# A change to a kernel

A Trainium2 kernel in raw Bass. Each change is traced through the code before it is run; then its result is given, and at the end why.

## The inputs

From the reference program:

~~~python
D_MODEL = 1024
BATCH = 1
SEQ = 512
DEPTH = 2
N_MIXERS = 2
N_RWKV_LAYERS = (DEPTH + 1) // 2
N_ATTN_LAYERS = DEPTH // 2
RWKV_HEAD_SIZE = 64
RWKV_HEADS = D_MODEL // RWKV_HEAD_SIZE
RWKV_DECAY_LORA = max(32, int(round(1.8 * D_MODEL ** 0.5 / 32)) * 32)
RWKV_AAA_LORA = max(32, int(round(1.8 * D_MODEL ** 0.5 / 32)) * 32)
RWKV_MV_LORA = max(32, int(round(1.3 * D_MODEL ** 0.5 / 32)) * 32)
RWKV_GATE_LORA = max(32, int(round(0.6 * D_MODEL ** 0.8 / 32)) * 32)
RWKV_LN_EPS = 64e-5
ATTN_HEAD_DIM = 64
ATTN_HEADS = D_MODEL // ATTN_HEAD_DIM
DILATION_PAIRS = ((128, 1), (512, 4), (2048, 16))
N_GROUPS = len(DILATION_PAIRS)
BAND_BLOCK = max(w // d for w, d in DILATION_PAIRS)
NUM_BUCKETS = 32
MAX_DISTANCE = max(w for w, _ in DILATION_PAIRS)
NEG_INF = -1e30
D_FF = -(-8 * D_MODEL // (3 * 256)) * 256
RMS_EPS = 1e-6
kernel_name = "hybrid_rwkv7_dilated_attn_trunk"
~~~

The reference program's inputs, by name, type and shape:

~~~text
x: float32 [1, 512, 1024]
mix_norm: float32 [2, 1024]
ffn_norm: float32 [2, 1024]
ffn_w_in: float32 [2, 1024, 5632]
ffn_w_out: float32 [2, 2816, 1024]
rwkv_mu: float32 [1, 6, 1024]
rwkv_w_rkv: float32 [1, 3, 1024, 1024]
rwkv_w0: float32 [1, 1024]
rwkv_w1: float32 [1, 1024, 64]
rwkv_w2: float32 [1, 64, 1024]
rwkv_a0: float32 [1, 1024]
rwkv_a1: float32 [1, 1024, 64]
rwkv_a2: float32 [1, 64, 1024]
rwkv_v0: float32 [0, 1024]
rwkv_v1: float32 [0, 1024, 32]
rwkv_v2: float32 [0, 32, 1024]
rwkv_g1: float32 [1, 1024, 160]
rwkv_g2: float32 [1, 160, 1024]
rwkv_k_k: float32 [1, 1024]
rwkv_k_a: float32 [1, 1024]
rwkv_r_k: float32 [1, 1024]
rwkv_ln_w: float32 [1, 1024]
rwkv_ln_b: float32 [1, 1024]
rwkv_w_o: float32 [1, 1024, 1024]
attn_w_qkv: float32 [1, 1024, 9216]
attn_q_gain: float32 [1, 3, 64]
attn_k_gain: float32 [1, 3, 64]
attn_w_o: float32 [1, 1024, 1024]
rel_bias: float32 [32, 48]
~~~

## The kernel

This version passes the check below. Parts that the changes do not touch are left out, as marked.

~~~python
import math
from contextlib import ExitStack
import numpy as np
import concourse.bass as bass
from concourse import mybir
F32 = mybir.dt.float32
F32R = mybir.dt.float32r
ALU = mybir.AluOpType
ACT = mybir.ActivationFunctionType
P = 128
S = 512
D = 1024
KC = D // P
HD = 64
NHP = D // P
# ... lines 16 to 18 left out
F = 2816
FC = F // P
LORA = 64
GLORA = 160
KAPPA = math.exp(-0.5)
NEG = -1e30
RAW = 2
PAN = 3
# ... lines 27 to 33 stand in the diff
PAN_IN0 = PAN_WO0 + KC
PAN_OUT0 = PAN_IN0 + 2 * FC
PAN_QKV = PAN_OUT0 + FC
PAN_WO1 = PAN_QKV + 9 * NHP
# ... lines 38 to 50 stand in the diff
N_LEV = 6
C_HALF = C_LEV + (N_LEV - 1) * CH
C_RESET = C_HALF + CH
C_OH = C_RESET + 512
N_CONST = C_OH + 3 * 384
def shape_constants():
    c = np.zeros((P, N_CONST), np.float32)
    i = np.arange(P)
    same = lambda m: (i[:, None] // m) == (i[None, :] // m)
    c[:, C_ID:C_ID + P] = np.eye(P)
    c[:, C_ONES:C_ONES + P] = 1.0
    c[:, C_HEAD:C_HEAD + P] = same(HD)
    c[:, C_MEAN:C_MEAN + P] = same(HD) / float(HD)
    row, col = (i % CH)[:, None], np.arange(CH)[None, :]
    c[:, C_SCORE:C_SCORE + CH] = -1.0 * (row < col)
    c[:, C_SCORE + CH:C_SCORE + P] = row <= col
    for e in range(2):
        flipped = (col % 2 == 1) & (row == col - 1)
        plain = (row % 2 == 1) & (col == row - 1)
        c[:, C_FIRST + e * CH:C_FIRST + (e + 1) * CH] = -1.0 * np.where((i // CH == e)[:, None], flipped, plain)
# ... lines 71 to 75 left out
    c[:, C_RESET:C_RESET + S] = (np.arange(S) % CH != 0)[None, :]
    u = np.arange(384)
    for g in range(3):
# ... lines 79 to 86 left out
        far = np.maximum(dist, 1).astype(np.float32)
        large = 16 + (np.log(far / np.float32(16)) / np.float32(math.log(2048 / 16)) * np.float32(16)).astype(np.int32)
        bucket = np.where(dist < 16, dist, np.minimum(large, 31))
        at = C_OH + g * 384
# ... lines 91 to 98 left out
O_RAW = 0
O_WHI = O_RAW + RAW * 1024
O_WLO = O_WHI + PAN * 1024
O_CON = O_WLO + PAN * 1024
O_PV = O_CON + 512
N_PV = len(VECS) * KC + 6 + 5
O_SM = O_PV + 160
O_RSTD = O_SM + 96
O_X = O_RSTD + S
O_A = O_X + KC * S
O_B = O_A + 2 * KC * S
TOTAL = 53120
K_EPS, K_LNEPS, K_KKB, K_ONE, K_ZERO = range(len(VECS) * KC + 6, N_PV)
O_TW = O_B
O_TA = O_TW + S
O_TG = O_TA + S
O_C1 = O_TG + 2 * S
O_H = O_C1
O_XX = O_H + (KC + 1) * S
O_XM = O_XX + KC * S
O_TMP = O_XM + 4 * KC * S
N_TMP = 3
O_OH = O_XM + 3 * KC * S
O_REL = O_OH + 3 * 384
# ... lines 123 to 127 left out
O_LWG = O_LWA + 2 * 2 * P
# ... lines 129 to 155 left out
O_YC = O_Y + S
O_KIN = O_YC + S
# ... lines 158 to 183 left out
F_CUTS = (0, O_A, O_C1, O_EP, O_VTOK, TOTAL)
R_CUTS = (0, O_A, O_C1, O_HD + 4 * S, O_HD + 37 * S, TOTAL)
def trunk(nc, xT, stream, lora_out, pvec, const, rel33, out):
    with ExitStack() as ctx:
# ... lines 188 to 195 left out
        def window(seen, off, n, lo, hi):
            for at, end, tensor in seen:
                if at <= off < end:
                    return tensor[lo:hi, off - at:off - at + n]
        as_f32, as_f32r = windows(F32, "f", F_CUTS), windows(F32R, "r", R_CUTS)
        ctx.enter_context(nc.sbuf_tensor("whole_map", [P, TOTAL], F32))
        banks = [ctx.enter_context(nc.psum_tensor(f"bank{i}", [P, 512], F32)) for i in range(8)]
# ... lines 203 to 209 left out
        def f(off, n=S, lo=0, hi=P):
            return window(as_f32, off, n, lo, hi)
        def r(off, n=S, lo=0, hi=P):
            return window(as_f32r, off, n, lo, hi)
        def rf(off, n=S, lo=0, hi=P):
            return r(off, n, lo, hi).bitcast(F32)
        def con(c, n=P, lo=0, hi=P):
            return f(O_CON + c, n, lo, hi)
        def vec(name, k, lo=0, hi=P):
            return f(O_PV + VECS.index(name) * KC + k, 1, lo, hi)
        def kol(c, lo=0, hi=P):
            return f(O_PV + c, 1, lo, hi)
        def xk(k):
            return f(O_X + k * S)
# ... lines 224 to 239 stand in the diff
        def vin(hp):
            return O_VIN + hp % 2 * S
        def proj_of_key(hp):
            return 2 * hp - 3
        def proj_of_value(hp):
            return 2 * hp - 2
        T_WO0 = PAN_PROJ
# ... lines 247 to 253 left out
        for chunks, tiles in ((KC, T_WO0), (KC, -N_PROJ), (KC, KC + 2 * FC), (FC, KC), (KC, T_OUT1 - T_QKV), (FC, KC)):
# ... lines 255 to 261 left out
        assert len(PANEL_AT) == N_PAN
# ... lines 263 to 266 left out
        SIDE = {0: [("w", 1), ("kk", 1), ("b_tr", 0), ("bonus", 1), ("akv", 0), ("mean", -1), ("var", -1),
                    ("first", 1), ("bsc", 1), ("ksc", 1), ("g", -1)],
                1: [("a", 1), ("v_tr", 0), ("a_tr", 0), ("k_tr", 0), ("akv", 0), ("first", 1), ("bsc", 1), ("ksc", 1)]}
# ... lines 270 to 297 left out
        NORM_ACC = [O_TMP + 2 * S] + [x + 5 * S for x in NORM_TMP]
        def p_of(t):
            if t < T_WO0:
                return t
            if t < T_OUT0:
                return t + N_PROJ
# ... lines 304 to 308 left out
        def full(eng, t):
            eng.wait_ge(s["dense"], TILE_AT[t])
        def freed(t):
            return s[f"tile_free{t % 2}"]
        block = ctx.enter_context(nc.Block())
        @block.sync
        def _(sp):
# ... lines 316 to 326 stand in the diff
                elif p >= RAW:
                    sp.wait_ge(s["dense"], PANEL_AT[p - RAW])
# ... lines 329 to 334 stand in the diff
                if hp >= 2:
                    sp.wait_ge(s["a_ps"], hp - 1)
                sp.dma_start(f(O_LWA + hp % 2 * 2 * P, 2 * P).rearrange("p (l n) -> p l n", l=2),
                             lora_out[:, 0:2, hp * P:(hp + 1) * P]).then_inc(s[f"lwa_in{hp % 2}"], 16)
            def output_gate_weights(hp):
                if hp >= 2:
                    sp.wait_ge(s["g_ps"], hp - 1)
                sp.dma_start(f(O_LWG + hp % 2 * 2 * P, 2 * P).rearrange("p (l n) -> p l n", l=2),
# ... lines 343 to 347 left out
            sp.wait_ge(s["bias_dma"], 48)
            for g in range(3):
                rows = bias_rows[g * 16 * 384:(g + 1) * 16 * 384]
                copies = bias_copies[g * 16 * P * 384:(g + 1) * 16 * P * 384]
                sp.dma_start(copies.rearrange("(h i u) -> h i u", h=16, i=P),
                             bass.AP(tensor=rows.tensor, offset=g * 16 * 384, ap=[[384, 16], [0, P], [1, 384]]))\
                    .then_inc(s["bias_rep"], 16)
            for k in range(-1, NHP - 1):
                if k + 3 < NHP:
                    gate_weights(k + 3)
                for p in (PAN_PROJ + 2 * (k + 2), PAN_PROJ + 2 * (k + 2) + 1):
                    if p < PAN_WO0 + RAW:
# ... lines 360 to 362 left out
            sp.wait_ge(s["dense"], PANEL_AT[PAN_PROJ + proj_of_value(NHP - 1)])
            for k in range(KC):
                sp.dma_start(xk(k), xT[k * P:(k + 1) * P, :]).then_inc(s["x_again"], 16)
            for p in range(PAN_WO0 + RAW, N_PAN):
                panel(p)
                hp, i = divmod(p - PAN_QKV, 9)
                if 0 <= hp < NHP and i in (7, 8):
                    h = i - 7
                    if hp == 0 and h == 0:
                        sp.wait_ge(s["bias_rep"], 48)
                        sp.wait_ge(s["hd_lo"], FC)
                        full(sp, T_QKV - 1)
                    if hp:
                        att_read(sp, 2 + h, (h, 3), hp - 1)
                    for g, at, width in ((0, 0, 2 * P), (1, 2 * P, P), (2, 3 * P, P)):
                        src = bass.AP(tensor=bias_copies.tensor, offset=(g * 16 + 2 * hp + h) * P * 384 + P - 1,
                                      ap=[[383, P], [1, width]])
                        sp.dma_start(f(O_BIAS + h * S + at, width), src).then_inc(s[f"bias_in{h}"], 16)
            out_k = out.rearrange("(k p) t -> k p t", p=P)
            for m in range(KC):
                sp.wait_ge(freed(T_OUT1 + m), (T_OUT1 + m) // 2 + 1)
                sp.dma_start(out_k[m], xk(m)).then_inc(s["out_done"], 16)
            sp.wait_ge(s["out_done"], 16 * KC)
        @block.tensor
        def _(pe):
            def mm(out, lhsT, rhs, start=True, stop=True):
                return nc.tensor.matmul(out, lhsT, rhs, start=start, stop=stop, skip_group_check=True)
            def flip(out, in_):
                return nc.tensor.transpose(out, in_, con(C_ID))
            def product(t, q0, rhs_hi, rhs_lo, chunks, gate=None, gate0=0):
                if t >= 2:
                    pe.wait_ge(freed(t), t // 2)
                bank = banks[t % 2]
                for j in range(chunks):
                    p, col = divmod(q0 + j, 8)
                    q = split_of(p)
                    if j == 0 or col == 0:
                        pe.wait_ge(s["w_lo"], q + 1)
                    if gate:
                        pe.wait_ge(s[gate], gate0 + j + 1)
                    w_hi = r(O_WHI + q % PAN * 1024 + col * P, P)
                    w_lo = r(O_WLO + q % PAN * 1024 + col * P, P)
                    mm(bank[:, :], w_hi, rhs_hi(j), j == 0, False)
                    mm(bank[:, :], w_hi, rhs_lo(j), False, False)
                    last = mm(bank[:, :], w_lo, rhs_hi(j), False, j == chunks - 1)
# ... lines 408 to 423 stand in the diff
                if t >= 2:
                    pe.wait_ge(freed(t), t // 2)
                pe.wait_ge(s[f"w_raw{t % RAW}"], 16 * (t // RAW + 1))
                for c in range(KC):
# ... lines 428 to 444 stand in the diff
                    return
                p = PAN_PROJ + n
                if c == 0:
                    pe.wait_ge(s[f"w_raw{p % RAW}"], 16 * (p // RAW + 1))
                    if n:
                        pe.wait_ge(s["proj_sb"], n)
                mixed = O_MIXK if n % 2 else O_MIXV
                last = mm(banks[6][:, :], raw(p, c), f(mixed + c * S), c == 0, c == KC - 1)
                if c == KC - 1:
                    last.then_inc(s["dense"], 1)
            def fill(b, name, hp):
                if SIDE_TURN[b][name, hp]:
                    pe.wait_ge(s[f"bank{b}_free"], SIDE_TURN[b][name, hp])
            def half(off, e, n=CH):
                return f(off, n, CH * e, CH * (e + 1))
            def chunk(off, hp, width, q, e):
                return off + hp % 2 * 4 * width + q * width + e * CH
            def gates(hp):
# ... lines 463 to 471 stand in the diff
                mm(banks[0][:, :], con(C_HEAD), f(O_Q1)).then_inc(s["kk_ps"], 1)
            def bonus_sum(hp):
                fill(0, "bonus", hp)
                pe.wait_ge(s["rk"], hp + 1)
                mm(banks[0][:, :], con(C_HEAD), f(O_Q1)).then_inc(s["bonus_ps"], 1)
            def value_flip(hp):
                fill(1, "v_tr", hp)
# ... lines 479 to 483 left out
            def removal_flip(hp):
                fill(1, "a_tr", hp)
# ... lines 486 to 489 left out
            def b_flip(hp):
                fill(0, "b_tr", hp)
# ... lines 492 to 495 left out
            def k_flip(hp):
                fill(1, "k_tr", hp)
# ... lines 498 to 501 left out
            def first_inverse(hp):
                for h in range(2):
                    fill(h, "first", hp)
                pe.wait_ge(s["ar_a"], hp + 1)
                pe.wait_ge(s["bt"], hp + 1)
                for q in range(NT):
# ... lines 508 to 510 left out
                    for e in range(2):
                        for h in range(2):
                            mm(to(e, h, e), b(e, h), a(e, h))
# ... lines 514 to 625 left out
            def readout(hp):
                quarters = [(e, h) for h in range(2) for e in range(2)]
                for q in range(NT):
                    pq = lambda e, h, n: half(O_PQ + h * S + q * P + n * HD, e)
                    to = lambda e, h, n: banks[4 + e][HD * h:HD * (h + 1), (n * 4 + q) * CH:(n * 4 + q + 1) * CH]
                    for e, h in quarters:
                        mm(to(e, h, 0), pq(e, h, 0), half(score(O_BU, hp, h, q, 1), e), q == 0, False)
                    for e, h in quarters:
                        mm(to(e, h, 1), pq(e, h, 1), half(score(O_BU, hp, h, q, 1), e), False, False)
                    for e, h in quarters:
                        last = mm(to(e, h, 1), half(O_VTOK + q * P + h * HD, e), half(score(O_KU, hp, h, q, 1), e),
                                  False, True)
                last.then_inc(s["ry_ps"], 1)
            def walk(hp, c):
# ... lines 640 to 649 left out
                last = mm(banks[7][:, at:at + CH], state, f(O_R2 + c * CH, CH))
                if c < NCH - 1:
                    mm(banks[7][:, 0:P], f(O_GT + c * P, P), state).then_inc(s["s_ps"], 1)
                else:
                    last.then_inc(s["y_ps"], 1)
            def mean(hp):
                fill(0, "mean", hp)
                pe.wait_ge(s["y_sb"], hp + 1)
                mm(banks[0][:, :], con(C_MEAN), f(O_Y)).then_inc(s["mean_ps"], 1)
            def variance(hp):
                fill(0, "var", hp)
                pe.wait_ge(s["y_sq"], hp + 1)
                mm(banks[0][:, :], con(C_MEAN), f(O_Y)).then_inc(s["var_ps"], 1)
            def output_gate(hp):
                fill(0, "g", hp)
                lw = O_LWG + hp % 2 * 2 * P
                pe.wait_ge(s[f"lwg_in{hp % 2}"], 16 * (hp // 2 + 1))
                mm(banks[0][:, :], f(lw, P), f(O_TG), True, False)
                mm(banks[0][:, :], f(lw + P, P, 0, GLORA - P), f(O_TG + S, S, 0, GLORA - P),
# ... lines 669 to 674 stand in the diff
                    gates(k + 1)
                if here:
                    off_diagonal(k, 1)
                if after:
                    key_norm_sum(k + 1)
                if before:
                    walk(k - 1, 1)
# ... lines 682 to 773 left out
            def projection_aux(hp, i):
                g, kind = divmod(i, 3)
                fill_att(4, i, hp)
                if kind < 2:
                    pe.wait_ge(s["q_sq"], 6 * hp + 2 * g + kind + 1)
                    mm(banks[4][:, :], con(C_HEAD), f(O_QQ)).then_inc(s["aux_ps"], 1)
                else:
                    pe.wait_ge(freed(T_QKV + 9 * hp + i), (T_QKV + 9 * hp + i) // 2 + 1)
# ... lines 782 to 784 left out
            def logits(hp, pair):
# ... lines 786 to 789 left out
                for e in range(2):
                    n = pair % 2 * 2 + e
                    for g in ((0,) if pair < 2 else (1, 2)):
                        first = P if pair < 2 and n == 0 else 0
# ... lines 794 to 842 left out
            for it in range(NHP + 1):
                a = it - 1
                for i in range(9):
                    if it < NHP:
                        t = T_QKV + 9 * it + i
                        product(t, 8 * (PAN_QKV + 9 * it + i), lambda c: r(O_XG + c * S),
# ... lines 849 to 866 left out
            for m in range(KC):
                product(T_WO1 + m, 8 * (PAN_WO1 + m), lambda c: r(O_O + c * S), lambda c: r(O_O + (KC + c) * S),
                        KC, "att_lo" if m == 0 else None)
            norm_sum(3)
            feed_forward(1, T_IN1, PAN_IN1, T_OUT1, PAN_OUT1, None)
        @block.scalar
        def _(act):
            A = nc.scalar.activation
            ahead = [0]
            def exp_ln_tables():
                nc.scalar.preload_act_table_set("natural_log_exp_and_others")
            def split_high(panel):
                while ahead[0] < N_SPLIT and panel_of(ahead[0]) <= panel:
                    q = ahead[0]
                    p = panel_of(q)
                    act.wait_ge(s[f"w_raw{p % RAW}"], 16 * (p // RAW + 1))
                    if q >= PAN:
                        act.wait_ge(s["dense"], PANEL_AT[panel_of(q - PAN)])
                    A(r(O_WHI + q % PAN * 1024, 1024), f(O_RAW + p % RAW * 1024, 1024), ACT.Copy)\
                        .then_inc(s["w_hi"], 1)
                    ahead[0] += 1
# ... lines 888 to 914 stand in the diff
            for g in range(3):
# ... lines 916 to 940 stand in the diff
            def half(off, e, n=S):
                return f(off, n, CH * e, CH * (e + 1))
            def key_squares(hp):
                if hp:
                    act.wait_ge(s["bonus_ps"], hp)
                if hp >= 2:
                    act.wait_ge(s["proj_sb"], proj_of_key(hp) + 1)
                A(f(O_Q1), kin(hp), ACT.Square, scale=vec("k_k", hp)).then_inc(s["kk_sq"], 1)
            def gates(hp):
# ... lines 950 to 952 left out
                side(0, (s["w_ps"], hp + 1), f(O_SW), ACT.Sigmoid, bias=vec("w0", hp))
                side(1, (s["a_ps"], hp + 1), f(O_SA), ACT.Sigmoid, bias=vec("a0", hp))
# ... lines 955 to 988 left out
            def keep_inverse(hp, n):
                act.wait_ge(s["u_ps"], (N_LEV - 1) * hp + n)
                lo, hi = (0, P) if n < N_LEV - 1 else (0, CH)
                A(f(O_TU + hp % 2 * 2 * S, S, lo, hi), banks[4][lo:hi, :], ACT.Copy).then_inc(s["u0_sb"], 1)
            def keep_solution(hp):
                act.wait_ge(s["z_ps"], hp + 1)
                for e in range(2):
                    A(half(O_PQ + S, e), banks[4 + e][CH * e:CH * (e + 1), :], ACT.Copy).then_inc(s["z1_sb"], 1)
# ... lines 997 to 1025 left out
            def keep_projected_key(hp):
                n = proj_of_key(hp)
                act.wait_ge(s["dense"], PANEL_AT[PAN_PROJ + n])
                act.wait_ge(s["kk"], hp - 1)
                act.wait_ge(s["kp"], hp - 1)
                A(kin(hp), banks[6][:, :], ACT.Copy).then_inc(s["proj_sb"], 1)
            def keep_projected_value(hp):
                n = proj_of_value(hp)
                act.wait_ge(s["dense"], PANEL_AT[PAN_PROJ + n])
# ... lines 1035 to 1037 left out
                A(f(vin(hp)), banks[6][:, :], ACT.Copy).then_inc(s["proj_sb"], 1)
            def output_high(hp):
                act.wait_ge(s["dense"], PANEL_AT[PAN_PROJ + proj_of_key(NHP - 1)])
                side_read(act, 0, "g", hp)
                A(r(O_A + (KC + hp) * S), f(O_A + hp * S), ACT.Copy).then_inc(s["yo_hi"], 1)
# ... lines 1043 to 1045 left out
            for k in range(-1, NHP + 1):
# ... lines 1047 to 1052 left out
                if after:
                    exp_ln_tables()
# ... lines 1055 to 1085 left out
                for hp in YO_AT.get(k, []):
                    output_high(hp)
                if k >= NHP - 2:
                    split_high(PAN_WO0 + 1)
            def residual(n, t0):
                for m in range(KC):
                    split_high(p_of(t0 + m) + LEAD)
                    i = KC * n + m
# ... lines 1094 to 1100 stand in the diff
                for i in range(FC):
                    split_high(p_of(t_in + 2 * i) + LEAD)
                    act.wait_ge(freed(t_in + 2 * i), (t_in + 2 * i) // 2 + 1)
                    A(f(O_FT + (2 + i % 2) * S), f(O_FT + i % 2 * S), ACT.Silu).then_inc(s["silu"], 1)
                    split_high(p_of(t_in + 2 * i + 1) + LEAD)
                    act.wait_ge(s["hd"], FC * n + i + 1)
                    A(r(O_HD + i * S), f(O_FT + (6 + i % 2) * S), ACT.Copy).then_inc(s["hd_hi"], 1)
            residual(0, T_WO0)
# ... lines 1109 to 1112 left out
            def squares(hp, i):
                g, kind = divmod(i, 3)
                if kind < 2:
                    n, t = 6 * hp + 2 * g + kind, T_QKV + 9 * hp + i
                    act.wait_ge(freed(t), t // 2 + 1)
# ... lines 1118 to 1120 left out
            def projection_aux(hp, i):
# ... lines 1122 to 1130 left out
                else:
                    free(A(f(O_VT + (hp % 2 * 3 + g) * S), banks[4][:, :], ACT.Copy), 4)
            def exps(hp, h, half):
                sm = O_SM + 40 * h
                act.wait_ge(s[f"neg_max{h}"], 2 * hp + half + 1)
                for n in range(4 * half, 4 * half + 4):
                    first = P if n == 0 else 0
                    tile = f(O_P + h * 4 * S + n * 2 * P + first, 2 * P - first)
# ... lines 1139 to 1151 left out
            def combine(hp):
                att_read(act, 7, None, hp)
                A(r(O_O + hp * S), f(O_DF), ACT.Copy).then_inc(s["att_hi"], 1)
            exp_ln_tables()
            for it in range(NHP + 1):
                a = it - 1
                for i in range(9):
# ... lines 1159 to 1176 left out
                    if i == 7:
# ... lines 1178 to 1180 left out
                        free(A(f(O_DW), banks[4][:, :], ACT.Sigmoid), 4)
                        exp_ln_tables()
                    if i == 6:
# ... lines 1184 to 1186 left out
                        free(A(f(O_OA), banks[6][:, :], ACT.Copy), 6)
# ... lines 1188 to 1190 left out
            for m in range(KC):
                split_high(p_of(T_OUT1 + m) + LEAD)
        @block.vector
        def _(dve):
            V = nc.vector
            TT, STT, TS = V.tensor_tensor, V.scalar_tensor_tensor, V.tensor_scalar
            ahead = [0]
            def split_low(panel):
                while ahead[0] < N_SPLIT and panel_of(ahead[0]) <= panel:
                    q = ahead[0]
                    dve.wait_ge(s["w_hi"], q + 1)
                    TT(r(O_WLO + q % PAN * 1024, 1024), f(O_RAW + panel_of(q) % RAW * 1024, 1024),
                       rf(O_WHI + q % PAN * 1024, 1024), ALU.subtract).then_inc(s["w_lo"], 1)
                    ahead[0] += 1
            def add_squares(i, sq, acc, first):
                dve.wait_ge(s["sq"], i + 1)
# ... lines 1207 to 1223 stand in the diff
                if k:
                    dve.wait_ge(s["h_part"], k)
                    STT(f(O_MIXK + (k - 1) * S), hk(k - 1, 1), vec("mu1", k - 1), f(O_XX + (k - 1) * S),
                        ALU.mult, ALU.add).then_inc(s["mix_k"], 1)
            for k in range(KC + 1):
                if k < KC:
                    dve.wait_ge(s["mix_k"], k + 1)
                    TT(f(O_XX + k * S), hk(k, 1), hk(k), ALU.subtract).then_inc(s["xx"], 1)
                if k:
# ... lines 1233 to 1241 stand in the diff
                    dve.wait_ge(s["mix_lo"], i - N_TMP + 1)
                STT(f(O_TMP + i % N_TMP * S), f(O_XX + k * S), vec(f"mu{MIX_ORDER[j]}", k), hk(k),
                    ALU.mult, ALU.add).then_inc(s["mix_t"], 1)
            def mix_low(i):
                dve.wait_ge(s["mix_hi"], i + 1)
# ... lines 1247 to 1262 stand in the diff
                    mix_low(i)
            def free(ins, b):
                return ins.then_inc(s[f"bank{b}_free"], 1)
            def half(off, e, n=S):
                return f(off, n, CH * e, CH * (e + 1))
            def decay_sums(hp):
                side_read(dve, 0, "w", hp)
                if hp:
                    dve.wait_ge(s["em"], hp)
                V.tensor_tensor_scan(f(O_CS), f(O_CM + C_RESET - C_SCORE), f(O_SW), 0.0, ALU.mult, ALU.add)\
# ... lines 1273 to 1276 left out
            def unit_key(hp):
# ... lines 1278 to 1280 left out
                STT(f(O_KK), kin(hp), vec("k_k", hp), f(O_RN), ALU.mult, ALU.mult).then_inc(s["kk"], 1)
            def bonus_terms(hp):
                dve.wait_ge(s["kp"], hp + 1)
                dve.wait_ge(s["kk_ps"], hp + 1)
                STT(f(O_Q1), f(O_A + hp * S), vec("r_k", hp), f(O_KS), ALU.mult, ALU.mult).then_inc(s["rk"], 1)
            def scale_at(hp):
                return O_SM + (8, 16, 32)[hp % 3]
            def chunk_scales(hp):
                dve.wait_ge(s["ep"], hp + 1)
                TT(f(scale_at(hp), NCH - 1).rearrange("p (c o) -> p c o", o=1),
                   bc(f(O_EP + CH, NCH * (CH + 1) - CH), (CH + 1, NCH - 1), (1, 1)),
                   f(O_SM + 1, NCH - 1).rearrange("p (c o) -> p c o", o=1), ALU.mult).then_inc(s["scale"], 1)
            def bonus(hp):
# ... lines 1294 to 1298 left out
                free(TT(f(O_BN + hp % 3 * S), banks[0][:, :], f(vin(hp)), ALU.mult), 0)
            def score_masks(hp, name, off):
                dve.wait_ge(s[f"{name}_ps"], hp + 1)
                for h in range(2):
                    free(TT(bc(f(off + hp % 2 * 2 * S + h * S), (P, NT), (1, P)),
# ... lines 1304 to 1311 left out
            def x_masked(hp, n):
                dve.wait_ge(s["x_ps"], (N_LEV - 1) * hp + n)
                for e in range(2):
                    lev = half(O_CM + C_LEV - C_SCORE + (n - 1) * CH, e, CH)
                    TT(bc(half(O_XI, e), (CH, 8), (1, CH)),
                       banks[2 + e][CH * e:CH * (e + 1), :].rearrange("p (t j) -> p t j", t=8),
                       bc(lev, (0, 8), (1, CH)), ALU.mult).then_inc(s["x_sb"], 1)
# ... lines 1319 to 1339 left out
            def readout(hp):
                dve.wait_ge(s["ry_ps"], hp + 1)
                for e in range(2):
# ... lines 1343 to 1345 left out
                    TT(bc(f(O_R2 + e * CH, S - e * CH), (P, NT), (1, CH)),
                       banks[4 + e][:, 0:4 * CH].rearrange("p (q i) -> p q i", q=NT),
                       bc(ar, (2 * P, NT), (1, CH)), ALU.add).then_inc(s["r2_sb"], 1)
            def walk(hp, c):
                dve.wait_ge(s["s_ps"], 6 * hp + c)
                STT(f(O_HB + c * P, P), banks[7][:, 0:P], f(scale_at(hp) + c, 1),
                    f(O_HB + c * P, P), ALU.mult, ALU.add).then_inc(s["s_sb"], 1)
            def add_states(hp):
# ... lines 1354 to 1357 left out
                TT(f(O_Y + CH + n, CH), f(O_Y + CH + n, CH), banks[7][:, 0:CH], ALU.add).then_inc(s["y_sb"], 1)
# ... lines 1359 to 1435 left out
            def residual(n, t0):
# ... lines 1437 to 1444 left out
                for m in range(KC):
# ... lines 1446 to 1448 left out
                    TT(xk(m), banks[(t0 + m) % 2][:, :], xk(m), ALU.add).then_inc(freed(t0 + m), 1)
                    dve.wait_ge(freed(t0 + m), (t0 + m) // 2 + 1)
                    if m >= 2:
                        dve.wait_ge(s["xg_lo"], i - 1)
                    TS(f(base + i % 2 * S), xk(m), vec(gain, m), None, ALU.mult).then_inc(s["xg_t"], 1)
# ... lines 1454 to 1456 left out
            def feed_forward(n, t_in, t_out):
# ... lines 1458 to 1461 left out
                dve.wait_ge(s["rstd"], 2 * n + 2)
                for i in range(FC):
# ... lines 1464 to 1466 left out
                    TT(f(O_FT + i % 2 * S), banks[t % 2][:, :], f(O_RSTD), ALU.mult)\
                        .then_inc(freed(t), 1)
                    split_low(p_of(t + 1) + LEAD)
                    full(dve, t + 1)
                    TT(f(O_FT + (4 + i % 2) * S), banks[(t + 1) % 2][:, :], f(O_RSTD), ALU.mult)\
                        .then_inc(freed(t + 1), 1)
# ... lines 1473 to 1475 left out
                    dve.wait_ge(freed(t + 1), (t + 1) // 2 + 1)
# ... lines 1477 to 1485 left out
            def take_projection(hp, i):
# ... lines 1487 to 1502 left out
                TT(out, in0, in1, ALU.mult).then_inc(freed(t), 1)
            def by_residue(off):
                return bc(f(off), (1, P), (P, 4))
            def norm_projection(hp, i):
                g, kind = divmod(i, 3)
                if kind < 2:
# ... lines 1509 to 1514 left out
                    if g:
                        STT(by_residue(to), bc(f(O_QR + n % 2 * S), (4, P), (1, 4)), gain,
                            bc(f(O_QS), (4, P), (1, 4)), ALU.mult, ALU.mult).then_inc(s["qk_norm"], 1)
# ... lines 1518 to 1520 left out
            def biased(hp, h, pair):
# ... lines 1522 to 1526 left out
                for e in range(2):
                    n = 2 * pair + e
                    first = P if n == 0 else 0
# ... lines 1530 to 1535 left out
            def negate_max(hp, h, half):
                sm = O_SM + 40 * h + 4 * half
                att_read(dve, 2 + h, (h, 2 * half + 1), hp)
                TS(f(sm + 8, 4), f(sm, 4), -1.0, None, ALU.mult).then_inc(s[f"neg_max{h}"], 1)
            def normalize(hp, h, half):
# ... lines 1541 to 1547 left out
                else:
                    TT(f(sm + 32, 4), f(sm, 4), f(sm + 32, 4), ALU.add).then_inc(s[f"lse{h}"], 1)
                dve.wait_ge(s["inv_sum"], inv)
                for n in range(4):
                    first = P if n == half == 0 else 0
                    tile = f(O_P + h * 4 * S + (4 * half + n) * 2 * P + first, 2 * P - first)
                    TS(tile, tile, f(sm + 24 + n, 1), None, ALU.mult).then_inc(s[f"probs{h}"], 1)
            def combine(hp):
# ... lines 1556 to 1562 left out
                TT(f(O_DF), f(O_DF), f(O_DW), ALU.mult).then_inc(s["o_step"], 1)
# ... lines 1564 to 1568 left out
            TS(f(O_SM + 90, 3), f(O_PV + len(VECS) * KC, 3), HD ** -0.5, None, ALU.mult).then_inc(s["q_gain"], 1)
            dve.wait_ge(s["q_gain"], 1)
            dve.wait_ge(s["rstd"], 3)
# ... lines 1572 to 1598 left out
            for m in range(KC):
# ... lines 1600 to 1602 left out
                TT(xk(m), banks[t % 2][:, :], xk(m), ALU.add).then_inc(freed(t), 1)
        @block.gpsimd
        def _(pool):
            TT, TS = nc.gpsimd.tensor_tensor, nc.gpsimd.tensor_scalar
            STT = nc.gpsimd.scalar_tensor_tensor
# ... lines 1608 to 1621 left out
            def gate_key(hp):
# ... lines 1623 to 1625 left out
                TS(f(O_KS), f(O_SA), vec("k_a", hp), f(O_SM + 24 + hp, 1), ALU.mult, ALU.add).then_inc(s["kscale"], 1)
# ... lines 1627 to 1629 left out
                TT(f(O_KS), f(O_KS), kin(hp), ALU.mult).then_inc(s["kp"], 1)
# ... lines 1631 to 1636 left out
            def scaled_receptance(hp):
# ... lines 1638 to 1640 left out
                TT(ar(hp, 1), by_chunk(O_A + hp * S), ep(1), ALU.mult).then_inc(s["ar_r"], 1)
            def scaled_removal(hp):
                pool.wait_ge(s["kk"], hp + 1)
                TT(ar(hp, 0), by_chunk(O_KK), ep(0), ALU.mult).then_inc(s["ar_a"], 1)
                TT(f(O_SA), f(O_SA), f(O_KK), ALU.mult).then_inc(s["b_vec"], 1)
            def scaled_keys(hp):
# ... lines 1647 to 1651 left out
                TT(f(O_BT + hp % 2 * S), f(O_SA), f(O_EM), ALU.mult).then_inc(s["bt"], 1)
                pool.wait_ge(s["kp"], hp + 1)
                TT(f(O_KT + hp % 2 * S), f(O_KS), f(O_EM), ALU.mult).then_inc(s["kt"], 1)
            def first_units(hp):
                for b in range(2):
                    side_read(pool, b, "first", hp)
                for e in range(2):
                    u = bc(f(O_TU + hp % 2 * 2 * S + e * S), (CH, 8), (1, CH))
                    TT(u, u, bc(unit, (0, 8), (1, CH)), ALU.add).then_inc(s["ui"], 1)
            def b_units(hp):
# ... lines 1662 to 1664 left out
                TT(b, b, bc(unit, (0, 8), (1, CH)), ALU.add).then_inc(s["bi"], 1)
            def finish(hp):
# ... lines 1667 to 1669 left out
                TT(f(O_YC), f(O_YC), f(O_RS), ALU.mult).then_inc(s["y_step"], 1)
                pool.wait_ge(s["y_step"], 2 * hp + 1)
                TS(f(O_YC), f(O_YC), vec("ln_w", hp), vec("ln_b", hp), ALU.mult, ALU.add).then_inc(s["y_step"], 1)
                pool.wait_ge(s["y_step"], 2 * hp + 2)
                TT(f(O_YC), f(O_YC), f(O_BN + hp % 3 * S), ALU.add).then_inc(s["fin"], 1)
            def output_low(hp):
                pool.wait_ge(s["yo_hi"], hp + 1)
                TT(r(O_A + hp * S), f(O_A + hp * S), rf(O_A + (KC + hp) * S), ALU.subtract).then_inc(s["yo_lo"], 1)
# ... lines 1678 to 1692 left out
def kernel(**inputs):
    import concourse.bacc as bacc
    from concourse.bass_utils import run_bass_kernel_spmd as run
    a = {k: np.asarray(v) for k, v in inputs.items()}
    def tiles(w):
        k, m = w.shape
        return w.reshape(k // P, P, m // P, P).transpose(2, 0, 1, 3).reshape(-1, P, P)
    def padded(w, rows, cols):
        out = np.zeros((rows, cols), np.float32)
        out[:w.shape[0], :w.shape[1]] = w
        return out
    w_in = [a["ffn_w_in"][i].reshape(D, 2, FC, P).transpose(0, 2, 1, 3).reshape(D, 2 * F) for i in range(2)]
    qkv = a["attn_w_qkv"][0].reshape(D, 9, NHP, P).transpose(0, 2, 1, 3).reshape(D, 9 * D)
# ... lines 1706 to 1718 stand in the diff
    pvec = np.zeros((P, N_PV), np.float32)
    for i, v in enumerate(vecs):
        pvec[:, i * KC:(i + 1) * KC] = v.reshape(KC, P).T
    at = len(vecs) * KC
    for g in range(3):
        pvec[:, at + g] = np.tile(a["attn_q_gain"][0, g], 2)
        pvec[:, at + 3 + g] = np.tile(a["attn_k_gain"][0, g], 2)
    pvec[:, K_EPS], pvec[:, K_LNEPS], pvec[:, K_KKB] = 1e-6, 64e-5, 8 * math.log(2)
    pvec[:, K_ONE] = 1.0
    arrays = {
        "xT": np.ascontiguousarray(a["x"][0].T), "stream": stream, "lora_out": lora, "pvec": pvec,
        "const": shape_constants(), "rel33": np.concatenate([a["rel_bias"], np.ones((1, 48), np.float32)]),
# ... lines 1731 to 1733 left out
    out = nc.dram_tensor("outT", (D, S), F32, kind="ExternalOutput").ap()
    trunk(nc, *ins, out)
    got = run(nc, [arrays], core_ids=[0]).results[0]["outT"]
    return np.ascontiguousarray(got.T)[None]
~~~

## The check

Each version is built for the chip and then run in the instruction-level simulator with its race detector on. The run must end, and the outputs must be finite and agree with the reference within bounds. A version can fail by a data race, a semaphore race, a deadlock, NaN or inf, wrong values, a read of memory that it has not written, or a refusal by the build. The simulator fills memory that was never written with NaN and refuses most reads of bytes that still belong to an earlier tile.

## Change 1, to the kernel above

~~~diff
--- before.py
+++ after.py
@@ -27,7 +27,7 @@
 LEAD = PAN - 1
 VECS = ["mix0", "ffn0", "mix1", "ffn1", "mu0", "mu1", "mu2", "mu3", "mu4", "mu5",
         "w0", "a0", "k_k", "k_a", "r_k", "ln_w", "ln_b"]
-PAN_K, PAN_V, PAN_W, PAN_R, PAN_A, PAN_G = 0, 2, 3, 4, 12, 13
+PAN_K, PAN_V, PAN_R, PAN_WA, PAN_G = 0, 2, 3, 11, 12
 PAN_PROJ = PAN_G + 2
 N_PROJ = 2 * NHP - 3
 PAN_WO0 = PAN_PROJ + N_PROJ
@@ -38,13 +38,13 @@
 PAN_IN1 = PAN_WO1 + KC
 PAN_OUT1 = PAN_IN1 + 2 * FC
 N_PAN = PAN_OUT1 + FC
-N_SPLIT = N_PAN - PAN_R - N_PROJ
+N_SPLIT = N_PAN - PAN_R - 1 - N_PROJ
 def is_split(p):
-    return PAN_R <= p < PAN_PROJ or p >= PAN_WO0
+    return PAN_R <= p < PAN_WA or PAN_G <= p < PAN_PROJ or p >= PAN_WO0
 def split_of(p):
-    return p - PAN_R if p < PAN_PROJ else p - PAN_R - N_PROJ
+    return p - PAN_R - (p > PAN_WA) - (N_PROJ if p >= PAN_WO0 else 0)
 def panel_of(q):
-    return q + PAN_R if q < PAN_PROJ - PAN_R else q + PAN_R + N_PROJ
+    return q + PAN_R + (q >= PAN_WA - PAN_R) + (N_PROJ if q >= PAN_PROJ - PAN_R - 1 else 0)
 C_ID, C_ONES, C_HEAD, C_MEAN = 0, 128, 256, 384
 C_SCORE, C_FIRST = 512, 640
 C_LEV = 768
@@ -224,16 +224,16 @@
         def hk(k, shift=0):
             return f(O_H + k * (S + 1) + 1 - shift)
         NORM_SUM = banks[7]
-        O_MIXK, O_MIXV, O_MIXW = O_A + KC * S, O_X, O_XM + 2 * KC * S
-        MIX_ORDER = [0, 4, 5]
-        MIX_END = [PAN_A, PAN_G, PAN_PROJ]
-        MIX_HI = [O_XM, O_XM + 2 * KC * S, O_XX]
-        MIX_LO = [O_XM + KC * S, O_XM + 3 * KC * S, None]
+        O_MIXK, O_MIXV = O_A + KC * S, O_X
+        O_MIXW, O_MIXA = O_XM + 2 * KC * S, O_XM + 3 * KC * S
+        MIX_ORDER = [0, 5]
+        MIX_HI = [O_XM, O_XX]
+        MIX_LO = [O_XM + KC * S, None]
         def mix_hi(j, k):
             return r(MIX_HI[j] + k * S)
         def mix_lo(j, k):
             return r(MIX_LO[j] + k * S) if MIX_LO[j] is not None else r(O_H + k * (S + 1) + 1)
-        MIXED_AT = {PAN_R + n: [KC + 3 * n + i for i in range(3) if 3 * n + i < 2 * KC] for n in range(6)}
+        MIXED_AT = {PAN_R + 4 + n: [KC + 2 * n, KC + 2 * n + 1] for n in range(4)}
         NORM_TMP = [O_NT0, O_NT1, O_NT1]
         def kin(hp):
             return f(O_KIN + hp % 2 * S)
@@ -316,11 +316,9 @@
             for k in range(KC):
                 sp.dma_start(hk(k), xT[k * P:(k + 1) * P, :]).then_inc(s[f"x_in{k}"], 16)
                 if k == 0:
-                    sp.dma_start(f(O_CON, 512), const[:, 0:512]).then_inc(s["con_in"], 16)
+                    sp.dma_start(con(C_ONES), const[:, C_ONES:C_ONES + P]).then_inc(s["ones_in"], 16)
+                if k == 1:
                     sp.dma_start(f(O_PV, N_PV), pvec).then_inc(s["con_in"], 16)
-                if k == 3:
-                    sp.dma_start(f(O_OH, 3 * 384, 0, 33), const[0:33, C_OH:C_OH + 3 * 384]).then_inc(s["oh_in"], 16)
-                    sp.dma_start(f(O_REL, 48, 0, 33), rel33).then_inc(s["oh_in"], 16)
             def panel(p):
                 if p >= RAW and is_split(p - RAW):
                     sp.wait_ge(s["w_lo"], split_of(p - RAW) + 1)
@@ -329,6 +327,11 @@
                 sp.dma_start(f(O_RAW + p % RAW * 1024, 1024), stream[p]).then_inc(s[f"w_raw{p % RAW}"], 16)
             for p in range(PAN_PROJ + RAW):
                 panel(p)
+                if p == 1:
+                    sp.dma_start(f(O_OH, 3 * 384, 0, 33), const[0:33, C_OH:C_OH + 3 * 384]).then_inc(s["oh_in"], 16)
+                    sp.dma_start(f(O_REL, 48, 0, 33), rel33).then_inc(s["oh_in"], 16)
+                    sp.dma_start(con(C_ID), const[:, C_ID:C_ID + P]).then_inc(s["con_in"], 16)
+                    sp.dma_start(con(C_HEAD, 2 * P), const[:, C_HEAD:C_HEAD + 2 * P]).then_inc(s["con_in"], 16)
             full(sp, T_WO0 - 1)
             sp.dma_start(f(O_CM, N_CM), const[:, C_SCORE:C_OH]).then_inc(s["mask_in"], 16)
             def gate_weights(hp):
@@ -408,16 +411,13 @@
                     if col == 7 or j == chunks - 1:
                         last.then_inc(s["dense"], 1)
             def norm_sum(n):
-                pe.wait_ge(s["sq_sum"], KC * (n + 1))
-                if n:
-                    pe.wait_ge(s["ln_norm"], n)
+                pe.wait_ge(s["sq_sum"], KC * n)
+                pe.wait_ge(s["ln_norm"], n)
                 mm(NORM_SUM[:, :], con(C_ONES), f(NORM_ACC[n])).then_inc(s["norm_ps"], 1)
-            pe.wait_ge(s["oh_in"], 32)
-            for g in range(3):
-                mm(banks[2 + g][0:16, 0:384], f(O_REL + 16 * g, 16, 0, 33),
-                   f(O_OH + 384 * g, 384, 0, 33)).then_inc(s["bias_ps"], 1)
-            pe.wait_ge(s["con_in"], 32)
-            norm_sum(0)
+            pe.wait_ge(s["ones_in"], 16)
+            for k in range(KC):
+                pe.wait_ge(s["sq"], k + 1)
+                mm(NORM_SUM[:, :], con(C_ONES), f(O_TMP + k % 2 * S), k == 0, k == KC - 1).then_inc(s["x_norm_ps"], 1)
             def raw(p, c):
                 return f(O_RAW + p % RAW * 1024 + c * P, P)
             def plain(t, mixed, gate):
@@ -428,17 +428,30 @@
                     pe.wait_ge(s[gate], c + 1)
                     last = mm(banks[t % 2][:, :], raw(t, c), f(mixed + c * S), c == 0, c == KC - 1)
                 last.then_inc(s["dense"], 1)
+            def decay_and_gate(t):
+                pe.wait_ge(freed(t), t // 2)
+                pe.wait_ge(s[f"w_raw{t % RAW}"], 16 * (t // RAW + 1))
+                for c in range(KC):
+                    pe.wait_ge(s["mix_w"], c + 1)
+                    pe.wait_ge(s["mix_a"], c + 1)
+                    w = O_RAW + t % RAW * 1024 + c * P
+                    mm(banks[t % 2][0:LORA, :], f(w, LORA), f(O_MIXW + c * S), c == 0, c == KC - 1)
+                    last = mm(banks[t % 2][LORA:P, :], f(w + LORA, LORA), f(O_MIXA + c * S), c == 0, c == KC - 1)
+                last.then_inc(s["dense"], 1)
             plain(PAN_K, O_MIXK, "mix_k")
             plain(PAN_K + 1, O_MIXK, "mix_k")
+            pe.wait_ge(s["oh_in"], 32)
+            for g in range(3):
+                mm(banks[2 + g][0:16, 0:384], f(O_REL + 16 * g, 16, 0, 33),
+                   f(O_OH + 384 * g, 384, 0, 33)).then_inc(s["bias_ps"], 1)
             plain(PAN_V, O_MIXV, "mix_v")
-            plain(PAN_W, O_MIXW, "mix_w")
-            t = PAN_R
-            for j in range(3):
-                first = t
-                while t < MIX_END[j]:
-                    product(t, 8 * t, lambda c, j=j: mix_hi(j, c), lambda c, j=j: mix_lo(j, c), KC,
-                            "mix_lo" if t == first else None, KC * j)
-                    t += 1
+            for t in range(PAN_R, PAN_WA):
+                product(t, 8 * t, lambda c: mix_hi(0, c), lambda c: mix_lo(0, c), KC,
+                        "mix_lo" if t == PAN_R else None)
+            decay_and_gate(PAN_WA)
+            for t in range(PAN_G, PAN_PROJ):
+                product(t, 8 * t, lambda c: mix_hi(1, c), lambda c: mix_lo(1, c), KC,
+                        "mix_lo" if t == PAN_G else None, KC)
             def project(k, step):
                 n, c = 2 * (k + 1) + step // KC, step % KC
                 if n >= N_PROJ:
@@ -463,9 +476,9 @@
                 lw = O_LWA + hp % 2 * 2 * P
                 pe.wait_ge(s[f"lwa_in{hp % 2}"], 16 * (hp // 2 + 1))
                 fill(0, "w", hp)
+                fill(1, "a", hp)
                 mm(banks[0][:, :], f(lw, P, 0, LORA), f(O_TW, S, 0, LORA)).then_inc(s["w_ps"], 1)
-                fill(1, "a", hp)
-                mm(banks[1][:, :], f(lw + P, P, 0, LORA), f(O_TA, S, 0, LORA)).then_inc(s["a_ps"], 1)
+                mm(banks[1][:, :], f(lw + P, P, LORA, P), f(O_TA, S, LORA, P)).then_inc(s["a_ps"], 1)
             def key_norm_sum(hp):
                 fill(0, "kk", hp)
                 pe.wait_ge(s["kk_sq"], hp + 1)
@@ -669,6 +682,7 @@
                    False, True).then_inc(s["g_ps"], 1)
             projected(pe)
             pe.wait_ge(s["bias_sb"], 3)
+            pe.wait_ge(s["con_in"], 48)
             for k in range(-1, NHP + 1):
                 here, after, before = 0 <= k < NHP, k + 1 < NHP, k >= 1
                 if after:
@@ -888,27 +902,33 @@
             def rsqrt_norm(n):
                 if n:
                     nc.scalar.preload_act_table_set("natural_log")
+                    act.wait_ge(s["norm_ps"], n)
                 else:
-                    exp_ln_tables()
-                act.wait_ge(s["norm_ps"], n + 1)
+                    act.wait_ge(s["x_norm_ps"], KC)
                 A(f(O_RSTD), NORM_SUM[:, :], ACT.Ln, bias=kol(K_EPS), scale=1.0 / D).then_inc(s["ln_norm"], 1)
                 act.wait_ge(s["ln_norm"], n + 1)
                 A(f(O_RSTD), f(O_RSTD), ACT.Exp, scale=-0.5).then_inc(s["rstd"], 1)
             def round_mixed(i):
                 act.wait_ge(s["mix_t"], i + 1)
                 A(mix_hi(*divmod(i, KC)), f(O_TMP + i % N_TMP * S), ACT.Copy).then_inc(s["mix_hi"], 1)
+            exp_ln_tables()
             for k in range(KC):
                 act.wait_ge(s[f"x_in{k}"], 16)
                 if k >= 2:
-                    act.wait_ge(s["sq_sum"], k - 1)
+                    act.wait_ge(s["x_norm_ps"], k - 1)
                 A(f(O_TMP + k % 2 * S), hk(k), ACT.Square).then_inc(s["sq"], 1)
-            act.wait_ge(s["con_in"], 32)
+            act.wait_ge(s["con_in"], 16)
             rsqrt_norm(0)
             for k in range(KC):
                 act.wait_ge(s["h"], k + 1)
                 if k == 0:
                     act.wait_ge(s["one_mu"], 1)
                 A(f(O_XX + k * S), hk(k), ACT.Identity, scale=f(O_SM + 48 + k, 1)).then_inc(s["h_part"], 1)
+            def take(t, off, func=ACT.Copy):
+                full(act, t)
+                A(f(off), banks[t % 2][:, :], func).then_inc(freed(t), 1)
+            take(PAN_K, O_KIN)
+            take(PAN_K + 1, O_KIN + S)
             for g in range(3):
                 act.wait_ge(s["bias_ps"], g + 1)
                 A(f(O_E + g * 384, 384, 0, 16), banks[2 + g][0:16, 0:384], ACT.Copy).then_inc(s["bias_sb"], 1)
@@ -916,25 +936,26 @@
                 act.wait_ge(s["bias_sb"], g + 1)
                 rows = bias_rows[g * 16 * 384:(g + 1) * 16 * 384].rearrange("(h u) -> h u", h=16)
                 act.dma_start(rows, f(O_E + g * 384, 384, 0, 16)).then_inc(s["bias_dma"], 16)
-            def take(t, off, func=ACT.Copy):
-                full(act, t)
-                A(f(off), banks[t % 2][:, :], func).then_inc(freed(t), 1)
-            take(PAN_K, O_KIN)
-            take(PAN_K + 1, O_KIN + S)
-            split_high(PAN_R + 1)
-            for i in range(4):
+            for i in range(3):
                 round_mixed(i)
+            split_high(PAN_R)
+            round_mixed(3)
             take(PAN_V, O_VIN)
             for i in range(4, KC):
                 round_mixed(i)
-            take(PAN_W, O_TW, ACT.Tanh)
+            split_high(PAN_R + 1)
             OUT = {PAN_R + k: (O_A + k * S, ACT.Copy) for k in range(KC)}
-            OUT.update({PAN_A: (O_TA, ACT.Copy), PAN_G: (O_TG, ACT.Sigmoid), PAN_G + 1: (O_TG + S, ACT.Sigmoid)})
+            OUT.update({PAN_G: (O_TG, ACT.Sigmoid), PAN_G + 1: (O_TG + S, ACT.Sigmoid)})
             for t in range(PAN_R, PAN_PROJ):
                 split_high(min(t + LEAD, PAN_PROJ - 1))
                 for i in MIXED_AT.get(t, []):
                     round_mixed(i)
-                take(t, *OUT[t])
+                if t == PAN_WA:
+                    full(act, t)
+                    A(f(O_TW, S, 0, LORA), banks[t % 2][0:LORA, :], ACT.Tanh)
+                    A(f(O_TA, S, LORA, P), banks[t % 2][LORA:P, :], ACT.Copy).then_inc(freed(t), 1)
+                else:
+                    take(t, *OUT[t])
             def side(b, ready, out, func=ACT.Copy, in_=None, **kw):
                 act.wait_ge(*ready)
                 return A(out, banks[b][:, :] if in_ is None else in_, func, **kw).then_inc(s[f"bank{b}_free"], 1)
@@ -1094,7 +1115,8 @@
                     base = NORM_TMP[n]
                     act.wait_ge(s["xg_t"], i + 1)
                     A(r(O_XG + m * S), f(base + i % 2 * S), ACT.Copy).then_inc(s["xg_hi"], 1)
-                    act.wait_ge(s["sq_sum"], KC + i - 1)
+                    if i >= 2:
+                        act.wait_ge(s["sq_sum"], i - 1)
                     A(f(base + (2 + i % 2) * S), xk(m), ACT.Square).then_inc(s["sq"], 1)
                 rsqrt_norm(n + 1)
             def feed_forward(n, t_in, t_out):
@@ -1207,17 +1229,15 @@
                 if first:
                     V.tensor_copy(f(acc), f(sq)).then_inc(s["sq_sum"], 1)
                 else:
-                    dve.wait_ge(s["sq_sum"], i)
+                    dve.wait_ge(s["sq_sum"], i - KC)
                     TT(f(acc), f(acc), f(sq), ALU.add).then_inc(s["sq_sum"], 1)
             for k in range(KC):
                 V.memset(f(O_H + k * (S + 1), 1), 0.0).then_inc(s["pad"], 1)
-            for k in range(KC):
-                add_squares(k, O_TMP + k % 2 * S, NORM_ACC[0], k == 0)
-            dve.wait_ge(s["rstd"], 1)
-            dve.wait_ge(s["con_in"], 32)
-            dve.wait_ge(s["pad"], KC)
+            dve.wait_ge(s["con_in"], 16)
             TS(f(O_SM + 48, KC), f(O_PV + VECS.index("mu1") * KC, KC), -1.0, 1.0, ALU.mult, ALU.add)\
                 .then_inc(s["one_mu"], 1)
+            dve.wait_ge(s["rstd"], 1)
+            dve.wait_ge(s["pad"], KC)
             for k in range(KC + 1):
                 if k < KC:
                     STT(hk(k), hk(k), vec("mix0", k), f(O_RSTD), ALU.mult, ALU.mult).then_inc(s["h"], 1)
@@ -1233,9 +1253,8 @@
                     dve.wait_ge(s["xx"], k)
                     STT(f(O_MIXV + (k - 1) * S), f(O_XX + (k - 1) * S), vec("mu2", k - 1), hk(k - 1),
                         ALU.mult, ALU.add).then_inc(s["mix_v"], 1)
-            for k in range(KC):
-                STT(f(O_MIXW + k * S), f(O_XX + k * S), vec("mu3", k), hk(k), ALU.mult, ALU.add)\
-                    .then_inc(s["mix_w"], 1)
+            def mix_lora(k, off, mu, done):
+                STT(f(off + k * S), f(O_XX + k * S), vec(mu, k), hk(k), ALU.mult, ALU.add).then_inc(s[done], 1)
             def mix(i):
                 j, k = divmod(i, KC)
                 if i >= N_TMP:
@@ -1247,16 +1266,22 @@
                 j, k = divmod(i, KC)
                 TT(mix_lo(j, k), f(O_TMP + i % N_TMP * S), rf(MIX_HI[j] + k * S), ALU.subtract)\
                     .then_inc(s["mix_lo"], 1)
-            split_low(PAN_R + 1)
             for i in range(KC + 1):
                 if i < KC:
                     mix(i)
                 if i:
                     mix_low(i - 1)
-            full(dve, PAN_W)
-            dve.wait_ge(s["bias_dma"], 48)
+                if i == 3:
+                    split_low(PAN_R)
+            split_low(PAN_R + 1)
             for t in range(PAN_R, PAN_PROJ):
                 split_low(min(t + LEAD, PAN_PROJ - 1))
+                if t == PAN_R:
+                    dve.wait_ge(s["bias_dma"], 48)
+                if t < PAN_R + 4:
+                    for k in (2 * (t - PAN_R), 2 * (t - PAN_R) + 1):
+                        mix_lora(k, O_MIXW, "mu3", "mix_w")
+                        mix_lora(k, O_MIXA, "mu4", "mix_a")
                 for i in MIXED_AT.get(t, []):
                     mix(i)
                 for i in MIXED_AT.get(t, []):
@@ -1706,13 +1731,14 @@
     g1 = padded(a["rwkv_g1"][0], D, 2 * P)
     wk, wv = (a["rwkv_w_rkv"][0, i].reshape(D, NHP, P) for i in (1, 2))
     projections = [w for hp in range(1, NHP) for w in (wv[:, hp], wk[:, hp + 1] if hp + 1 < NHP else None)]
-    parts = [wk[:, 0], wk[:, 1], wv[:, 0], padded(a["rwkv_w1"][0], D, P), a["rwkv_w_rkv"][0, 0],
-             padded(a["rwkv_a1"][0], D, P), g1, *projections[:N_PROJ], a["rwkv_w_o"][0], w_in[0],
+    parts = [wk[:, 0], wk[:, 1], wv[:, 0], a["rwkv_w_rkv"][0, 0],
+             np.concatenate([a["rwkv_w1"][0], a["rwkv_a1"][0]], axis=1), g1, *projections[:N_PROJ], a["rwkv_w_o"][0], w_in[0],
              a["ffn_w_out"][0], qkv, a["attn_w_o"][0], w_in[1], a["ffn_w_out"][1]]
     stream = np.concatenate([tiles(w) for w in parts])
     stream = np.ascontiguousarray(stream.reshape(N_PAN, 8, P, P).transpose(0, 2, 1, 3)).reshape(N_PAN, P, 8 * P)
     g2 = a["rwkv_g2"][0]
-    lora = np.stack([padded(w, P, D) for w in (a["rwkv_w2"][0], a["rwkv_a2"][0], g2[:P], g2[P:])], axis=1)
+    w2a2 = np.concatenate([a["rwkv_w2"][0], a["rwkv_a2"][0]], axis=0)
+    lora = np.stack([padded(w, P, D) for w in (w2a2, w2a2, g2[:P], g2[P:])], axis=1)
     vecs = [a["mix_norm"][0], a["ffn_norm"][0], a["mix_norm"][1], a["ffn_norm"][1], *a["rwkv_mu"][0],
             a["rwkv_w0"][0], a["rwkv_a0"][0], a["rwkv_k_k"][0], a["rwkv_k_a"][0], a["rwkv_r_k"][0],
             a["rwkv_ln_w"][0], a["rwkv_ln_b"][0]]
~~~

### Trace

Step 1. The hunks, in the diff's order.
- Panel constants: decay and a-gate weights share panel `PAN_WA = 11`; `PAN_K, PAN_V, PAN_R, PAN_G` = 0, 2, 3, 12; `PAN_PROJ` = 14.
- `N_SPLIT`, `is_split`, `split_of`, `panel_of`: panel 11 becomes unsplit.
- Mix layout: `O_MIXW`, `O_MIXA` take the third and fourth KC blocks of O_XM; `MIX_ORDER = [0, 5]`.
- SP loads: ones on `ones_in`; pvec, identity and head/mean all on `con_in`; oh/rel after panel 1.
- PE: the input norm sums squares in bank 7 with `x_norm_ps`; bias matmuls move; `decay_and_gate` is new; the second gate matmul reads partitions 64 to 127; `con_in` wait of 48.
- ACT: waits on `x_norm_ps`, `con_in` 16, reordered rounding, Tanh/Copy split by partition.
- DVE: squares loop removed, `con_in` 16 moved earlier, `mix_lora` into O_MIXW and O_MIXA.
- Host: w1|a1 concatenated by columns, w2|a2 by rows.

Step 2. Index maps. q=0 gives 3 and q=7 gives 10. At q=8, `q >= PAN_WA - PAN_R` holds, so the panel is 12; q=9 gives 13. At q=10, `PAN_PROJ - PAN_R - 1` is 10, so the panel is 10+3+1+13 = 27 = PAN_WO0. `split_of(12)` = 12-3-1 = 8, `split_of(27)` = 27-3-1-13 = 10. The maps are inverse to each other.

Step 3. Input norm. Does ACT overwrite O_TMP under the PE? Square k=2 waits `x_norm_ps` for 1, which is the matmul that read slot 0; k=7 waits for 6, matmul 5, slot 1. The PE waits `sq` k+1 before each. `start` is k==0 only, so bank 7 sums eight terms, and Ln waits for KC. Later norms use `sq_sum` from zero: the add waits `i - KC`, which is 1 for i=9, and `norm_sum(1)` waits for KC. The counts agree.

Step 4. Constant loads. SP issues, in order, with no other wait visible in the hunk:

`if k == 1: sp.dma_start(f(O_PV, N_PV), pvec).then_inc(s["con_in"], 16)`

then x chunks 2 to 7, then `panel(0)` and `panel(1)`. In `panel`, both waits are conditioned on `p >= RAW`, and RAW is 2, so neither panel waits. At `p == 1` SP issues oh and rel, then

`sp.dma_start(con(C_ID), ...).then_inc(s["con_in"], 16)`
`sp.dma_start(con(C_HEAD, 2 * P), ...).then_inc(s["con_in"], 16)`.

So three DMAs on `con_in` can be in flight together, reaching 48 in all. Which waits take part? DVE has `dve.wait_ge(s["con_in"], 16)` ahead of the `TS` that reads mu1 from O_PV. ACT has `act.wait_ge(s["con_in"], 16)` ahead of `rsqrt_norm(0)`, which reads `kol(K_EPS)`. PE waits for 48.

Step 5. Does 16 mean that pvec has landed? Could SP queue order give that? The Trainium skill's DMA page says that completion is not FIFO per issuing engine, that a DMA's engines each post a +1 independently, and that a wait on a semaphore shared by two in-flight DMAs can pass before the first has fully landed. Each of these transfers spans 128 partitions, so k may be 16: for instance 10 increments from pvec, 4 from the identity and 2 from the head DMA make 16, with parts of O_PV still missing. Does any consumer hold SP back before the identity DMA? Nothing between the pvec DMA and it waits on DVE or ACT, so no edge does. Does another wait cover pvec? ACT has by then waited for every `x_in{k}`, and x loads 2 to 7 follow pvec on SP's queue over the same partitions, so for ACT they likely cover it. DVE's first wait after the memsets is this one. Before the change both readers waited for 32, the full total of the two DMAs on `con_in`. The suspicion stands: different increments can meet DVE's wait.

Step 6. The other shared DMA semaphores, for contrast. `oh_in` is waited at 32, its total; `bias_dma` at 48, its total. `x_in{k}` is one per chunk. `w_raw{p % RAW}` is reused only after the panel two earlier was consumed. `ones_in` carries one DMA. Only the two waits of 16 on `con_in` are partial.

Step 7. O_MIXA against O_OH: both start at O_XM + 3*KC*S. PE reads O_OH for the bias, ACT copies `bias_ps`, then issues the `bias_dma` DMAs. DVE waits `bias_dma` 48 at `t == PAN_R` before the first `mix_lora`, so the overlay is ordered.

Step 8. Mixing. At t = 3..6 DVE writes pairs 0,1 up to 6,7 of mix_w and mix_a. The g mix starts at t=7 with i=8,9, ending at t=10 with i=14,15. ACT rounds into O_XX + k*S only after `mix_t`, and every `mix_lora` read of XX precedes that on DVE. First mix: at i=3 DVE runs mix(3) and mix_low(2), then `split_low(3)`; ACT has rounded 0..2 and then runs `split_high(PAN_R)`. There is no circular wait.

Step 9. `decay_and_gate(11)`: bank 1, freed count 5, met by panels 1, 3, 5, 7 and 9. The two outputs lie in quadrants 0-1 and 2-3, so each `c == 0` start clears only its own bits, as the PSUM page says of quadrants. Gate operands `lw + P` and O_TA both start at partition 64, matching w2 over a2. Legal and matching.

Step 10. The Tanh carries no increment; the following Copy does. ACT's queue is strict FIFO by the skill, though the page states no completion rule for this; it is a lesser doubt. How `s` creates `ones_in`, `x_norm_ps` and `mix_a` is in left-out lines.

Step 11. Weighing: the arithmetic, layout and ordering elsewhere hold. The certain fault is structural: `con_in` >= 16 is waited on while three unordered DMAs feed it, and it is met very early. The forecast is a semaphore race at the `con_in` waits; stale O_PV reads are its consequence and rank behind it.

Verdict before the run: it fails with a semaphore race (chance of passing: 10 in 100).

### Result

The version failed with a semaphore race.

~~~text
SemaphoreRace: SP (I-66) increments semaphore 103:con_in from 16 to 32 and is not ordered after DVE (I-15547)'s wait for it >= 16, which can be met by SP (I-55) (incremented it to 16) and also by this update: on hardware the wait may pass after either.
~~~

## Trying a fix

Steps 4 and 5 found this: SP (I-55) is the pvec DMA, SP (I-66) a later `con_in` DMA, and DVE (I-15547) the wait of 16. Every wait needs its semaphore's full total, so the four loads are paired, 32 each.

~~~diff
--- before.py
+++ after.py
@@ -317,5 +317,5 @@
                 sp.dma_start(hk(k), xT[k * P:(k + 1) * P, :]).then_inc(s[f"x_in{k}"], 16)
                 if k == 0:
-                    sp.dma_start(con(C_ONES), const[:, C_ONES:C_ONES + P]).then_inc(s["ones_in"], 16)
+                    sp.dma_start(con(C_ONES), const[:, C_ONES:C_ONES + P]).then_inc(s["con_in"], 16)
                 if k == 1:
                     sp.dma_start(f(O_PV, N_PV), pvec).then_inc(s["con_in"], 16)
@@ -331,6 +331,6 @@
                     sp.dma_start(f(O_OH, 3 * 384, 0, 33), const[0:33, C_OH:C_OH + 3 * 384]).then_inc(s["oh_in"], 16)
                     sp.dma_start(f(O_REL, 48, 0, 33), rel33).then_inc(s["oh_in"], 16)
-                    sp.dma_start(con(C_ID), const[:, C_ID:C_ID + P]).then_inc(s["con_in"], 16)
-                    sp.dma_start(con(C_HEAD, 2 * P), const[:, C_HEAD:C_HEAD + 2 * P]).then_inc(s["con_in"], 16)
+                    sp.dma_start(con(C_ID), const[:, C_ID:C_ID + P]).then_inc(s["ones_in"], 16)
+                    sp.dma_start(con(C_HEAD, 2 * P), const[:, C_HEAD:C_HEAD + 2 * P]).then_inc(s["ones_in"], 16)
             full(sp, T_WO0 - 1)
             sp.dma_start(f(O_CM, N_CM), const[:, C_SCORE:C_OH]).then_inc(s["mask_in"], 16)
@@ -415,5 +415,5 @@
                 pe.wait_ge(s["ln_norm"], n)
                 mm(NORM_SUM[:, :], con(C_ONES), f(NORM_ACC[n])).then_inc(s["norm_ps"], 1)
-            pe.wait_ge(s["ones_in"], 16)
+            pe.wait_ge(s["con_in"], 32)
             for k in range(KC):
                 pe.wait_ge(s["sq"], k + 1)
@@ -683,5 +683,5 @@
             projected(pe)
             pe.wait_ge(s["bias_sb"], 3)
-            pe.wait_ge(s["con_in"], 48)
+            pe.wait_ge(s["ones_in"], 32)
             for k in range(-1, NHP + 1):
                 here, after, before = 0 <= k < NHP, k + 1 < NHP, k >= 1
@@ -918,5 +918,5 @@
                     act.wait_ge(s["x_norm_ps"], k - 1)
                 A(f(O_TMP + k % 2 * S), hk(k), ACT.Square).then_inc(s["sq"], 1)
-            act.wait_ge(s["con_in"], 16)
+            act.wait_ge(s["con_in"], 32)
             rsqrt_norm(0)
             for k in range(KC):
@@ -1234,5 +1234,5 @@
             for k in range(KC):
                 V.memset(f(O_H + k * (S + 1), 1), 0.0).then_inc(s["pad"], 1)
-            dve.wait_ge(s["con_in"], 16)
+            dve.wait_ge(s["con_in"], 32)
             TS(f(O_SM + 48, KC), f(O_PV + VECS.index("mu1") * KC, KC), -1.0, 1.0, ALU.mult, ALU.add)\
                 .then_inc(s["one_mu"], 1)
~~~

`con_in` now carries the ones and pvec, `ones_in` the identity and head matrices. Each ends at 32, and every printed wait asks for 32, so no increment can stand in for another. No semaphore is added, and any left-out `con_in` wait of 32 keeps its old meaning. The main risk is a fault hidden so far, likely the Tanh without an increment ahead of the Copy in the `PAN_WA` branch. Chance of passing: 66 in 100.

The patched version passed the check.

The run confirms that the race is gone and that the Tanh draws no complaint; nothing was run on a chip. It does not test the ACT hunk alone. The patch cures the fault, but PE's first ones matmul now also waits for `pvec`, and DVE's `TS` for the ones; ACT already waited for the ones through `x_norm_ps`. A semaphore for `pvec` alone would avoid both. "Every wait needs its semaphore's full total" is too broad: the `w_raw` waits are partial, with later loads held back. It is also false that a left-out `con_in` wait of 32 would keep its old meaning: before the change, 32 covered the identity and head matrices too, and now it covers only the ones and `pvec`. Whether the left-out lines hold such a wait cannot be seen here.

## Why change 1 failed

The deciding rule is in the message and on the Trainium skill's DMA page: with two DMAs in flight on one semaphore, a wait can pass before the first has landed. Before the change two DMAs fed `con_in`, and PE, ACT and DVE all waited for 32, the total. The page reports stale data measured on trn2, so a chip could read stale `O_PV`; that was not run here.

The trace in hindsight. Steps 4 and 5 decided it, and what they say of the three DMAs, the missing edge and DVE's wait holds. The example 10 + 4 + 2 = 16 recounts correctly, and so do the total of 48, the former 32, and the index maps (27 for q = 10).

The result confirms DVE's wait; ACT's is left unnamed by the message. Step 6 ends with a false sentence: the two waits of 16 on `con_in` are not the only partial ones, since the `w_raw` waits are partial too and are safe because `panel` holds the later loads back. Step 10's doubt about the Tanh without its own increment stands in the patched version as well: the checker accepted it, which settles nothing for the chip. Step 10 also left the creation of `ones_in`, `x_norm_ps` and `mix_a` to unprinted lines; the patched version relies on the same names and adds none.

To carry over. When a change adds DMAs to a semaphore, recount its total and check that every wait on it asks for the whole total, or that something orders the later DMAs after the wait or after the increments that the wait counts; issue order on SP does not make 16 mean the first load.
